# A change to a kernel

A Trainium2 kernel in raw Bass. Each change is traced through the code before it is run; then its result is given, and at the end why.

## The inputs

From the reference program:

~~~python
D_MODEL = 1024
BATCH = 1
SEQ = 512
DEPTH = 1
DEC_BATCH = 8
DEC_SEQ = 1
PAST_LEN = 2048
PAGE_SIZE = 128
HEAD_DIM = 64
GDN_HEADS = 8
FOX_HEADS = 8
GDN_WIDTH = GDN_HEADS * HEAD_DIM
FOX_WIDTH = FOX_HEADS * HEAD_DIM
MIX_WIDTH = GDN_WIDTH + FOX_WIDTH
CONV_WIDTH = 4
GDN_CHUNK = 64
FOX_BLOCK = 128
PROJ_SPLITS = (GDN_WIDTH, GDN_WIDTH, GDN_WIDTH, GDN_WIDTH, GDN_HEADS, GDN_HEADS, FOX_WIDTH, FOX_WIDTH, FOX_WIDTH, FOX_HEADS)
PROJ_WIDTH = 4 * GDN_WIDTH + 2 * GDN_HEADS + 3 * FOX_WIDTH + FOX_HEADS
PEER_HEADS = 8
N_KEYS = 128
N_EXPERTS = N_KEYS * N_KEYS
PEER_TOPK = 16
PEER_DK_HALF = 128
PEER_BLOCK = 256
N_MOD = 6
EPS = 1e-6
kernel_name = 'hymba_gdn_fox_peer_adaln_step'
~~~

The reference program's inputs, by name, type and shape:

~~~text
x_prompt: float32 [1, 512, 1024]
x_sample: float32 [8, 1, 1024]
cache_k: float32 [1, 160, 128, 8, 64]
cache_v: float32 [1, 160, 128, 8, 64]
cache_logf: float32 [1, 160, 128, 8]
state_conv: float32 [1, 8, 3, 1536]
state_delta: float32 [1, 8, 8, 64, 64]
page_table: int32 [8, 16]
c_prompt: float32 [1, 1024]
c_sample: float32 [8, 1024]
w_mod: float32 [1, 1024, 6144]
b_mod: float32 [1, 6144]
w_in: float32 [1, 1024, 3608]
conv_w: float32 [1, 4, 1536]
a_log: float32 [1, 8]
dt_bias: float32 [1, 8]
gdn_norm_w: float32 [1, 64]
fox_fb: float32 [1, 8]
w_out: float32 [1, 1024, 1024]
peer_wq: float32 [1, 1024, 2048]
peer_subkeys: float32 [1, 8, 2, 128, 128]
peer_u: float32 [1, 16384, 1024]
peer_v: float32 [1, 16384, 1024]
final_norm_w: float32 [1024]
~~~

## The kernel

This version passes the check below. Parts that the changes do not touch are left out, as marked.

~~~python
from contextlib import ExitStack
from dataclasses import dataclass
import concourse.bass as bass
from concourse import mybir
F32 = mybir.dt.float32
U32 = mybir.dt.uint32
I32 = mybir.dt.int32
ALU = mybir.AluOpType
ACT = mybir.ActivationFunctionType
AXX = mybir.AxisListType.X
P = 128
D_MODEL, SEQ, NB = 1024, 512, 8
HEADS, HD = 8, 64
WID = HEADS * HD
PAGES = 16
KT = D_MODEL // P
TILES = SEQ // P
TOK = SEQ + NB
CONV = 3 * WID
TAPS = 4
NEXP, NKEY, TOPK, PH = 16384, 128, 16, 8
# ... lines 22 to 27 left out
LATE = 1
# ... lines 29 to 44 left out
def hybrid_decoder_step(nc, a, o):
    ctx = ExitStack()
    with ctx:
        sems = {}
        def S(name):
            if name not in sems:
                sems[name] = ctx.enter_context(nc.semaphore(name))
            return sems[name]
        def sb(name, shape, dt=F32):
            return ctx.enter_context(nc.sbuf_tensor(name, shape, dt))
        def dram(name, shape):
            return nc.dram_tensor(name, shape, F32, kind="Internal").ap()
        ident = sb("ident", [P, P])
# ... lines 58 to 65 left out
        HT = sb("HT", [P, KT, TOK])
        MV = sb("MV", [P, 4, D_MODEL])
        RQ64 = sb("RQ64", [P, 328])
        R1 = sb("R1", [P, 14336])
        R2 = sb("R2", [P, 14700])
        banks = [ctx.enter_context(nc.psum_tensor(f"bank{i}", [P, 512], F32)) for i in range(8)]
        def part(_t, _at, _n, /, **dims):
            v = _t[:, _at:_at + _n]
            if not dims:
                return v
            names = list(dims)
            return v.rearrange(f"row ({' '.join(names)}) -> row {' '.join(names)}", **{k: dims[k] for k in names[1:]})
        GT = part(R1, 0, 6144, t=TILES, c=CONV)
        GZ = [part(R1, 6144 + (t + 3) % TILES * WID, WID) for t in range(TILES)]
# ... lines 80 to 136 left out
        PVA = part(small, 896, 32, b=NB, j=4)
        W = [part(R2, n * 4096, 4096, k=KT, n=512) for n in range(2)]
# ... lines 139 to 145 stand in the diff
        X1 = part(R1, 8320, 2048, n=2, d=D_MODEL)
        LB = [[part(R2, b * 3584 + i * 512, 512, m=4, c=P) for i in range(7)] for b in range(2)]
# ... lines 148 to 155 left out
        def gates_of(i):
            return GZ[i] if i < LATE else LATE_GATES
        H2 = [part(R2, 10240, 1024), MV[:, 3, :]]
        HS2 = part(R2, 12652, 1024)
# ... lines 160 to 168 stand in the diff
        V16 = part(R1, 10880, 32, p=2, n=16)
        I16 = R1[:, 10912:10944].bitcast(U32).rearrange("q (p n) -> q p n", p=2)
        IF = part(R1, 10944, 32, p=2, n=16)
# ... lines 172 to 197 left out
        def h2_rows(t):
            return H2[t % 2] if t < TILES else HS2[0:NB, :]
        def x1_rows(t):
            return X1[:, t % 2, :] if t < TILES else XS1[0:NB, :]
# ... lines 202 to 217 left out
        SS = small[:, 540:560]
# ... lines 219 to 239 left out
        CWN = small[0:48, 896:1024]
# ... lines 241 to 253 left out
        mod_d = dram("mod_d", [9, 6 * D_MODEL])
        scs_d = dram("scs_d", [NB, 2048])
        pick_d = dram("pick_d", [2, NB * PH, TOPK])
        gt_d = dram("gt_d", [TILES, P, CONV])
        gz_d = dram("gz_d", [TILES, P, WID])
        pools = {"A": [0, 1, 2], "V": [3], "D": [4, 5, 6, 7]}
        taken = {"A": 0, "V": 0, "D": 0}
        job_of = {}
        newest = [None]
        last_job = []
        def take_bank(job, pool):
            n = taken[pool]
            taken[pool] += 1
            size = len(pools[pool])
            b = pools[pool][n % size]
            if n >= size:
                nc.tensor.wait_ge(S(f"bank{b}_free"), n // size)
            job_of[job] = (b, n // size + 1)
            newest[0] = job
            return banks[b]
        def full_bank(eng, job):
            b, use = job_of[job]
            eng.wait_ge(S(f"bank{b}_full"), use)
            return banks[b]
        def job_done(eng, job):
            b, use = job_of[job]
            eng.wait_ge(S(f"bank{b}_full"), use)
        def job_read(eng, job):
            b, use = job_of[job]
            eng.wait_ge(S(f"bank{b}_free"), use)
        def full(job):
            return S(f"bank{job_of[job][0]}_full")
        def free(job):
            return S(f"bank{job_of[job][0]}_free")
# ... lines 288 to 298 left out
        before = [next((m for m in range(n - 1, -1, -1) if slot_of[m] == slot_of[n]), None) for n in range(len(chunks))]
# ... lines 300 to 322 left out
            w_parts += [(tile, "wo", c) for c in range(2)] + [(tile, "wq", c) for c in range(4)]
# ... lines 324 to 337 left out
        STEPS = 16
        UNITS = TILES * PH
# ... lines 340 to 364 left out
        def nth_norm(name):
            return 5 + NORMS.index(name)
        def nth_h2(t):
            return 5 + t
        SAMPLES = UNITS
        units = list(range(28)) + [SAMPLES] + list(range(28, UNITS))
        steps_ = [(n, s_) for n in units for s_ in range(NB if n == SAMPLES else STEPS)]
        at_step = {step_: g for g, step_ in enumerate(steps_)}
        AHEAD, BEHIND = 3, 2
        events = range(len(steps_) + BEHIND)
        def step_at(e):
            return steps_[e] if 0 <= e < len(steps_) else (None, None)
# ... lines 377 to 385 left out
        def _(pe):
            def mm(out, lhsT, rhs, start=True, stop=True, sem=None, **k):
                i = nc.tensor.matmul(out, lhsT, rhs, start=start, stop=stop, **k)
                if sem is not None:
                    i.then_inc(sem, 1)
                return i
            def tr(out, in_, sem=None):
                n = in_.shape[0]
                i = nc.tensor.transpose(out, in_, ident[0:n, 0:n])
                if sem is not None:
                    i.then_inc(sem, 1)
# ... lines 397 to 403 left out
            pe.wait_ge(S("silu_c"), 1)
            b = take_bank("cT", "A")
# ... lines 406 to 412 stand in the diff
                b = take_bank(("mod", j), "D")
                for k in range(KT):
# ... lines 415 to 419 left out
            def mod_spread(j):
                pe.wait_ge(S("mod_row"), 4 * j + 4)
                b = take_bank(("mp", j), "A")
                for g in range(4):
                    mm(b[:, g * P:(g + 1) * P], ident[:, 32 * g:32 * g + 1].to_broadcast([P, P]), MR(j), sem=full(("mp", j)) if g == 3 else None)
                b = take_bank(("ms", j), "A")
                for g in range(4):
                    mm(b[0:NB, g * P:(g + 1) * P], ident[:, 32 * g + 1:32 * g + 9], MR(j), sem=full(("ms", j)) if g == 3 else None)
# ... lines 428 to 433 left out
            def first_turn(t):
                n = P if t < 4 else NB
                pe.wait_ge(S("h_ready"), t + 1)
# ... lines 437 to 631 left out
            def decay(i, hb):
                b = take_bank(("dec", i, hb), "D")
                for m, h in enumerate(range(hb, HEADS, 2)):
                    mm(b[:, m * P:(m + 1) * P], G[:, i, h:h + 1].to_broadcast([P, P]), upper[:, :],
                       sem=full(("dec", i, hb)) if m == 3 else None)
# ... lines 637 to 699 left out
            def state_step(i):
                b = take_bank(("dS", i), "D")
                for j in range(4):
                    mm(b[:, j * P:(j + 1) * P], delta(i).kG[:, j * P:(j + 1) * P], delta(i).VN[:, 2 * j:2 * j + 2, :].rearrange("p h d -> p (h d)"),
                       sem=full(("dS", i)) if j == 3 else None)
            def out_turn(i, half):
# ... lines 706 to 710 left out
                job = ("oT", i, half)
# ... lines 712 to 715 left out
            def mix_part(t, c, w, ks, last=None):
                n = P if t < 4 else NB
                job = ("wo", c, t)
# ... lines 719 to 754 left out
            def second_turn(t, half):
# ... lines 756 to 760 left out
                job = ("h2T", t, half)
# ... lines 762 to 764 left out
            def query_part(i, c, j, w, ks):
                n = P if i < TILES - 1 else P + NB
                job = ("qT", i, c, j)
# ... lines 768 to 772 left out
            def scores(i, c):
# ... lines 774 to 776 left out
                for j in range(4):
                    mm(b[:, j * P:(j + 1) * P], QT[:, c * 4 + j, 0:P], KEYT[:, c * 4 + j, :], sem=full(("score", i, c)) if j == 3 else None)
                if i == TILES - 1:
                    b = take_bank(("score", 4, c), "D")
                    for j in range(4):
                        mm(b[0:NB, j * P:(j + 1) * P], QT[:, c * 4 + j, P:P + NB], KEYT[:, c * 4 + j, :], sem=full(("score", 4, c)) if j == 3 else None)
# ... lines 783 to 798 left out
            def head_scores(h):
# ... lines 800 to 802 left out
                for x in range(2):
                    mm(b[:, x * P:(x + 1) * P], QT[:, 2 * h + x, 0:P], KEYT[:, 2 * h + x, :], sem=full(("score", 0, 0, h)) if x else None)
# ... lines 805 to 817 left out
            w = w_slot(pe, 0, "wq", 1)
            for j in range(4):
# ... lines 820 to 827 stand in the diff
                        if j == 4:
                            pe.wait_ge(S("sample_attention"), 1)
                    w = w_slot(pe, i, "wo", c) if q == 0 else W[w_parts.index((i, "wo", c)) % 2]
# ... lines 831 to 862 left out
            def sample_row(t, half):
                b = take_bank(("row", t, half), "D")
                mm(b[:, :], ident[0:NB, t:t + 1].to_broadcast([NB, P]), HS2[0:NB, half * 512:half * 512 + 512], sem=full(("row", t, half)))
# ... lines 866 to 868 left out
            def value_step(g, n, s_):
                t, h = divmod(n, PH)
                k = n * STEPS + s_
# ... lines 872 to 878 stand in the diff
                mm(hi[:, :], DG[:, k % 4, :], UV[g % UN][:, 1536:2048], first, last, S("v_used"))
            def value_pair(g, n, s_):
                t, h = divmod(n, PH)
                k = n * STEPS + s_
# ... lines 883 to 889 stand in the diff
                for bank, at in ((lo, 1024), (hi, 1536)):
                    for b in range(2):
                        mm(bank[64 * b:64 * b + 64, :], DGH[:, (k + b) % 4, :], UV[(g + b) % UN][:, at:at + 512], first, last,
                           S("v_used") if bank is hi else None)
            def sample_step(g, t):
                pe.wait_ge(S("weights"), g + 1)
                if t == 0:
                    take_bank(("ys", 0), "D")
                    take_bank(("ys", 1), "D")
                pe.wait_ge(S(f"uv_in{g % UN}"), 16 * (g // UN + 1))
                for half in range(2):
                    mm(banks[job_of["ys", half][0]][0:NB, :], AM[:, t * 8:t * 8 + 8], UV[g % UN][:, 1024 + half * 512:1536 + half * 512], t == 0, t == NB - 1,
                       S("v_used") if half else None)
            for e in events:
                g = e - BEHIND
                n, s_ = step_at(g)
                if n == SAMPLES:
                    sample_step(g, s_)
                elif n is not None and n >= PAIRED * PH:
# ... lines 909 to 914 stand in the diff
                    sample_row(t, half)
                if step_at(e) == (26, 2):
                    pe.wait_ge(S("picks_in"), 32)
                    b = take_bank("ixT", "D")
                    tr(b[:, 0:8], EISF[0:NB, :])
                    tr(b[:, 8:16], GTS[0:NB, :], full("ixT"))
# ... lines 921 to 927 stand in the diff
            act.wait_ge(S("cT_ready"), 1)
            nc.scalar.sem_inc(free("cT"), 1)
            b = full_bank(act, "cwT")
            A(small[:, 72:120], b[:, 0:48], ACT.Copy).then_inc(free("cwT"), 1)
            def first_root(t):
                n = P if t < 4 else NB
                act.wait_ge(S("sumsq"), t + 1)
                A(SS[0:n, 5 + t:6 + t], SS[0:n, t:t + 1], ACT.Sqrt, scale=1.0 / D_MODEL, bias=EPSB[0:n, :]).then_inc(S("root"), 1)
            def first_turned(t):
                n = P if t < 4 else NB
                for half in range(2):
                    b = full_bank(act, ("hT", t, half))
                    A(HT[:, half * 4:half * 4 + 4, t * P:t * P + n], b[:, 0:4 * n].rearrange("p (k n) -> p k n", k=4),
                      ACT.Copy).then_inc(S("hT_ready"), 1)
                    act.wait_ge(S("hT_ready"), 2 * t + half + 1)
                    act.sem_inc(free(("hT", t, half)), 1)
            first_root(0)
            for j in range(4):
                b = full_bank(act, ("mp", j))
                A(MV[:, j // 2, j % 2 * 512:j % 2 * 512 + 512], b[:, :], ACT.Copy).then_inc(S("mv_in"), 1)
                act.wait_ge(S("mv_in"), 2 * j + 1)
                act.sem_inc(free(("mp", j)), 1)
                b = full_bank(act, ("ms", j))
                A(MV[0:NB, 2 + j // 2, j % 2 * 512:j % 2 * 512 + 512], b[0:NB, :], ACT.Copy).then_inc(S("mv_in"), 1)
                act.wait_ge(S("mv_in"), 2 * j + 2)
                act.sem_inc(free(("ms", j)), 1)
            def sample_rows(job, col, func, scale=1.0):
                b = full_bank(act, job)
                for g in range(4):
                    A(PS[0:NB, col + g * P:col + (g + 1) * P], b[32 * g:32 * g + NB, 0:P], func, scale=scale).then_inc(S("sample_cols"), 1)
                    cols_done[0] += 1
                act.wait_ge(S("sample_cols"), cols_done[0])
                act.sem_inc(free(job), 1)
            cols_done = [0]
            for t in range(5):
                first_turned(t)
                if t < 4:
                    first_root(t + 1)
                    b = full_bank(act, ("fv", t))
                    A(VT[:, t, :], b[:, :], ACT.Copy).then_inc(free(("fv", t)), 1)
            sample_rows(("fq", 4), COL_FQ, ACT.Copy, HD ** -0.5)
            sample_rows(("fv", 4), COL_FV, ACT.Copy)
            for name, dst, scale, col in (("fq", FQ, HD ** -0.5, COL_FQ), ("fk", FK, 1.0, COL_FK)):
                if name == "fk":
                    sample_rows((name, 4), col, ACT.Copy, scale)
                for j in range(4):
                    b = full_bank(act, (name, j))
                    A(dst[:, j, :], b[:, :], ACT.Copy, scale=scale).then_inc(S(name + "_ready"), 1)
                    act.wait_ge(S(name + "_ready"), j + 1)
                    act.sem_inc(free((name, j)), 1)
            for t in range(4):
                b = full_bank(act, ("gz", t))
                A(GZ[t], b[:, :], ACT.Silu).then_inc(free(("gz", t)), 1)
# ... lines 981 to 1070 left out
            def solve_out(i, hb, lv):
# ... lines 1072 to 1074 left out
                A(delta(i).BATCH[hb][0], b[:, :].rearrange("p (m c) -> p m c", m=4), ACT.Copy,
                  scale=1.0 if i < LATE else -1.0).then_inc(free(("T", i, hb, lv)), 1)
            def corrected(i, hb, lv, name):
                b = full_bank(act, (name, i, hb, lv))
                A(delta(i).BATCH[hb][3 if name == "X" else 4], b[:, :].rearrange("p (m c) -> p m c", m=4),
                  ACT.Copy).then_inc(free((name, i, hb, lv)), 1)
            def keys_out(i):
                b = full_bank(act, ("wt", i))
                A(delta(i).WT, b[:, :].rearrange("p (j c) -> p j c", j=4), ACT.Copy).then_inc(free(("wt", i)), 1)
            def values_out(i):
                b = full_bank(act, ("vn", i))
                A(delta(i).VN, b[:, :].rearrange("p (h d) -> p h d", h=8), ACT.Copy).then_inc(free(("vn", i)), 1)
# ... lines 1087 to 1104 left out
            def root(name, t):
                n = P if t < 4 else NB
                act.wait_ge(S("sumsq"), nth_norm(name) + 1)
                A(SS[0:n, 5 + t:6 + t], SS[0:n, t:t + 1], ACT.Sqrt, scale=1.0 / D_MODEL, bias=EPSB[0:n, :]).then_inc(S("root"), 1)
            def second_turned(t, half):
# ... lines 1110 to 1112 left out
                A(HT[:, half * 4:half * 4 + 4, t * P:t * P + n], b[:, 0:4 * n].rearrange("p (k n) -> p k n", k=4),
                  ACT.Copy).then_inc(free(("h2T", t, half)), 1)
            def halves(t):
                low, high = h2_rows(t)[0:64], h2_rows(t)[64:P]
                act.wait_ge(S("h_ready"), nth_h2(t) + 1)
                job_done(act, ("h2T", t, 1))
                if t:
                    act.wait_ge(S("dots"), at_step[t * PH - 1, STEPS - 1] + 1)
                A(H2HIGH[64:P], high, ACT.Copy).then_inc(S("half_rows"), 1)
                A(H2HIGH[0:64], high, ACT.Copy).then_inc(S("half_rows"), 1)
                act.wait_ge(S("half_rows"), 3 * t + 2)
                A(high, low, ACT.Copy).then_inc(S("half_rows"), 1)
            def query_out(i, c, j):
                b = full_bank(act, ("qT", i, c, j))
                if i and j == 0:
                    act.wait_ge(S("picked"), (i - 1) * PH + 2 * c + 2)
                n = P if i < TILES - 1 else P + NB
                A(QT[:, c * 4 + j, 0:n], b[:, 0:n], ACT.Copy).then_inc(free(("qT", i, c, j)), 1)
            def scores_out(i, c):
                b = full_bank(act, ("score", i, c))
# ... lines 1133 to 1142 stand in the diff
                b = full_bank(act, ("key", q))
                A(KEYT[:, q * 4:q * 4 + 4, :], b[:, :].rearrange("p (b n) -> p b n", b=4), ACT.Copy).then_inc(free(("key", q)), 1)
# ... lines 1145 to 1149 left out
            def diagonal(g):
# ... lines 1151 to 1155 left out
                if k >= 4:
                    act.wait_ge(S("v_used"), at_step[divmod(k - 4, STEPS)] + 1)
                dst, ones_ = (DGH, FOLD) if n < PAIRED * PH else (DG, ident[:, :])
                A(dst[:, k % 4, :], ones_, ACT.Copy, scale=AG[:, n % 4, s_:s_ + 1]).then_inc(S("diagonal"), 1)
            def gelu(q):
# ... lines 1161 to 1169 left out
                for x in range(s_, s_ + 2):
                    if n == SAMPLES:
                        A(AM[:, 9 * x:9 * x + 1], DOTS[:, x:x + 1], ACT.Copy, scale=GTT[:, x:x + 1]).then_inc(S("weights"), 1)
                    else:
                        gate = (GATS if n < PAIRED * PH else GAT)[:, n % 4, x:x + 1]
                        A(AG[:, n % 4, x:x + 1], AG[:, n % 4, x:x + 1], ACT.Copy, scale=gate).then_inc(S("weights"), 1)
                diagonal(2 * q)
                diagonal(2 * q + 1)
            def head_scores_out(h):
                b = full_bank(act, ("score", 0, 0, h))
                A(QT[:, 2 * h:2 * h + 2, 0:P], b[:, 0:256].rearrange("p (b n) -> p b n", b=2), ACT.Copy).then_inc(free(("score", 0, 0, h)), 1)
# ... lines 1181 to 1190 left out
            def sample_mix(c):
                b = full_bank(act, ("wo", c, 4))
                for g in range(4):
                    at = c * 512 + g * P
                    A(HS2[0:NB, at:at + P], b[32 * g:32 * g + NB, 0:P], ACT.Copy).then_inc(S("sample_mix"), 1)
                act.wait_ge(S("sample_mix"), 4 * c + 4)
                act.sem_inc(free(("wo", c, 4)), 1)
# ... lines 1198 to 1225 left out
                elif kind == "oT":
                    out_turned(i, 0)
# ... lines 1228 to 1237 stand in the diff
                    gates(n + 1)
                if n is not None and n % PH == 2 and PH < n < SAMPLES and s_ == 9:
                    root(f"f{n // PH - 1}", n // PH - 1)
# ... lines 1241 to 1251 left out
        def _(dve):
            V = nc.vector
            count = [0]
            def step(ins):
                count[0] += 1
                ins.then_inc(S("dve_steps"), 1)
            def settle():
                dve.wait_ge(S("dve_steps"), count[0])
# ... lines 1260 to 1263 left out
            V.tensor_tensor(ident[:, :], E, C, ALU.is_equal).then_inc(S("ident_ready"), 1)
# ... lines 1265 to 1305 left out
                V.tensor_tensor(out, out, sh, ALU.add).then_inc(S("h_ready"), 1)
# ... lines 1307 to 1688 left out
            def state_update(i):
# ... lines 1690 to 1701 left out
                dve.sem_inc(S("state"), 2)
            dve.wait_ge(S("decays"), 3)
            dve.wait_ge(S("values_read"), 16)
            dve.sem_inc(S("sq_free"), 1)
            for i in range(LATE):
# ... lines 1707 to 1711 left out
                for lv in range(7):
# ... lines 1713 to 1721 left out
                    if i == 0:
                        if 2 <= lv <= 4:
                            norm_scale(lv - 1)
                        if 1 <= lv <= 3:
# ... lines 1726 to 1728 left out
                            dve.sem_inc(S("sq_free"), 1)
# ... lines 1730 to 1737 left out
                sample_heads_at(z)
                sample_values_at(z)
# ... lines 1740 to 1745 stand in the diff
                if t == 4:
                    x, h, sh, sc = x.rearrange("p (k c) -> p k c", k=KT), h.rearrange("p (k c) -> p k c", k=KT), SH2S, SC2S
                norm_apply(nth_norm(name), x, h, sh, sc, squares_of(t, n))
            def mix_out(t, c):
                n, g1 = (P, G1) if t < 4 else (NB, G1S)
                cs = slice(c * 512, (c + 1) * 512)
                if c == 0:
                    if t < 4:
                        dve.wait_ge(S(f"x_in{t % 2}"), (48, 32)[t % 2] + 16 * (t // 2 + 1))
# ... lines 1755 to 1761 stand in the diff
                    step(V.tensor_tensor(tmp, tmp, g1[0:n, cs], ALU.mult))
                    settle()
                else:
                    b = full_bank(dve, ("wo", c, t))
                    V.tensor_tensor(tmp, b[0:n, :], g1[0:n, cs], ALU.mult).then_inc(free(("wo", c, t)), 1)
                    job_read(dve, ("wo", c, t))
                step(V.tensor_tensor(x, x, tmp, ALU.add))
                if t == 0:
# ... lines 1770 to 1776 left out
                    else:
                        V.scalar_tensor_tensor(tmp, x, 1.0, x, ALU.mult, ALU.mult, accum_out=SS[:, 0:1]).then_inc(S("sumsq"), 1)
                        dve.wait_ge(S("sumsq"), nth_norm("p0") + 1)
# ... lines 1780 to 1783 left out
            def norm_halves():
                h, r = h2_rows(0), SS[:, 5:6]
                dve.wait_ge(S("root"), nth_norm("p0") + 1)
                step(V.reciprocal(r, r))
                settle()
# ... lines 1789 to 1795 stand in the diff
            dve.wait_ge(S("iota"), 3)
            step(V.tensor_copy(IOTA16, IOTAI))
            step(V.tensor_tensor(FOLD, ident[:, 0:64], ident[:, 64:P], ALU.add))
# ... lines 1799 to 1801 left out
            def picks(n, src, fv, eix, paired=False, split=False):
# ... lines 1803 to 1824 left out
                for rnd in range(2):
# ... lines 1826 to 1831 left out
                    if rnd == 0 and split:
                        yield from experts(rows, n, eix, paired, 0, 8)
                        settle()
                        dve.sem_inc(S("first_picks"), 1)
# ... lines 1836 to 1864 left out
            def prompt_picks(n):
# ... lines 1866 to 1871 left out
                dve.sem_inc(S("picked"), 1)
                yield
            def sample_picks():
# ... lines 1875 to 1878 left out
                dve.sem_inc(S("sample_picks"), 1)
# ... lines 1880 to 1885 left out
            def dot(g):
                n, s_ = steps_[g]
                if n % PH == s_ == 0 and n < UNITS:
                    if n < PAIRED * PH:
                        dve.wait_ge(S("half_rows"), 3 * (n // PH) + 3)
                    else:
                        dve.wait_ge(S("h_ready"), nth_h2(n // PH) + 1)
# ... lines 1893 to 1898 left out
                else:
                    V.scalar_tensor_tensor(u, u, 1.0, H2HIGH if s_ % 2 and n < PAIRED * PH else H2[n // PH % 2], ALU.mult, ALU.mult, accum_out=DOT[:, n % 4, s_:s_ + 1]).then_inc(S("dots"), 1)
            def gate_scale(n):
# ... lines 1902 to 1907 left out
                else:
                    for a_, b in blocks:
                        dst, src_ = slice(64 * a_, 64 * a_ + 64), slice(64 * b, 64 * b + 64)
                        step(V.tensor_scalar(GATS[dst, x, b:16:2], GAT[src_, x, a_:16:2], SUMG[src_, x:x + 1], None, ALU.mult))
# ... lines 1912 to 1923 stand in the diff
                step(V.tensor_tensor(y, y, x1_rows(t), ALU.add))
                settle()
                V.scalar_tensor_tensor(x1_rows(t), y, 1.0, y, ALU.mult, ALU.mult, accum_out=SS[0:n, t:t + 1]).then_inc(S("sumsq"), 1)
            def out_rows(t):
                return H2[t % 2] if t < TILES else HS2[0:NB, :]
            def finish(t):
                n, y = (P if t < 4 else NB), out_rows(t)
# ... lines 1931 to 1937 stand in the diff
                settle()
                V.tensor_scalar(GT64[0:64], GT64[0:64], SUM64[0:64], None, ALU.mult).then_inc(S("sample_picks"), 1)
            def sample_indices():
# ... lines 1941 to 1944 left out
                job_read(dve, "ixT")
# ... lines 1946 to 1962 stand in the diff
                elif kind == "tokens":
# ... lines 1964 to 2023 left out
        def _(pool):
# ... lines 2025 to 2028 left out
            T = nc.gpsimd.tensor_tensor
            n = [0]
            def step(ins):
                n[0] += 1
                ins.then_inc(S("pool_steps"), 1)
                pool.wait_ge(S("pool_steps"), n[0])
# ... lines 2035 to 2076 left out
            def mask(i, hb, lv):
# ... lines 2078 to 2084 left out
                T(M, AT, level[:, lv:lv + 1, :].to_broadcast([P, 4, P]), ALU.mult).then_inc(S(f"level{hb}"), 1)
# ... lines 2086 to 2090 left out
            def gather(g):
# ... lines 2092 to 2098 left out
                if g >= UN:
                    pool.wait_ge(S("v_used"), g - UN + 1)
                idx = IXT[:, s_:s_ + 1] if n == SAMPLES else EIX[:, n % 4, s_:s_ + 1]
                nc.gpsimd.indirect_dma_start(UV[g % UN], None, a["peer_uv"][0], bass.IndirectOffsetOnAxis(ap=idx, axis=0)).then_inc(S(f"uv_in{g % UN}"), 16)
# ... lines 2103 to 2110 left out
        def _(sp):
            def load(dst, src, sem, **k):
                sp.dma_start(dst, src, **k).then_inc(S(sem), 16)
            stored = {}
            def store(dst, src, sem):
                sp.dma_start(dst, src, allow_slow_non_contiguous=src.shape[-1] == 1).then_inc(S(sem), 16)
# ... lines 2117 to 2123 stand in the diff
                    job_done(sp, last_job[before[n]])
                load(slot(name), src, f"ring{slot_of[n]}_loaded")
# ... lines 2126 to 2136 left out
            def x_load(t):
                if t >= 2:
                    sp.wait_ge(S("h_ready"), t - 1)
# ... lines 2140 to 2238 left out
            for sem in ("samp_out", "samples_out"):
                sp.wait_ge(S(sem), stored[sem])
# ... lines 2241 to 2254 left out
            for sem in ("samp_out", "samples_out"):
                sp.wait_ge(S(sem), stored[sem])
            sp.sem_inc(S("psbuf_free"), 1)
# ... lines 2258 to 2264 left out
            def value_pages(n):
# ... lines 2266 to 2275 left out
                if q == 0:
                    if b >= 2:
# ... lines 2278 to 2284 stand in the diff
            for z in range(LEVELS_END):
                if z - 2 in MOD_AT[3:]:
# ... lines 2287 to 2296 left out
                    if max(0, value_turn(n) - (3 if n < 16 else 2)) == z:
                        value_pages(n)
# ... lines 2299 to 2306 stand in the diff
                load(LATE_TOKENS, gt_d[i], "late_in")
                load(LATE_GATES, gz_d[i], "late_in")
# ... lines 2309 to 2311 left out
            def weights_in(m):
                i, name, c = w_parts[m]
                if m >= 2:
                    pi, pname, pc = w_parts[m - 2]
                    job_done(sp, ("qT", pi, pc, 3) if pname == "wq" else ("wo", pc, rows_of(pi)[-1]))
                load(W[m % 2], {"wo": w_out, "wq": wq}[name][:, :, c * 512:(c + 1) * 512], f"w{m % 2}_loaded")
# ... lines 2318 to 2324 stand in the diff
            weights_in(0)
            job_done(sp, ("pt", 7))
            load(KN, a["peer_subkeys"][0].rearrange("h p n c -> n (h p) c"), "keys_in")
            weights_in(1)
# ... lines 2329 to 2336 stand in the diff
            def post_slot(i, kind, c=0, j=0, q=0):
                if kind == "wo" and j == rows_of(i)[-1] and q == 3:
                    weights_in(w_parts.index((i, "wo", c)) + 2)
                elif kind == "wq" and j == 3 and q == 1:
# ... lines 2341 to 2346 stand in the diff
                        weights_in(w_parts.index((i, "wo", c)))
                elif kind == "oT":
                    job_done(sp, ("oT", i, 0))
                    if i + 1 < TILES:
                        late_in(i + 1)
                    else:
                        load(G1S[0:NB], mod_d[1:9, 2 * D_MODEL:3 * D_MODEL], "g1_in")
                        tile_in(4)
                        for x, dst in enumerate((SH2S, SC2S)):
                            load(dst, mod_d[1:9, (3 + x) * D_MODEL:(4 + x) * D_MODEL].rearrange("b (k c) -> b k c", k=KT), "mv2_in")
                        sp.wait_ge(S("state"), 9)
                        for r_ in range(2):
# ... lines 2359 to 2365 stand in the diff
            for n in range(UNITS):
                for s_ in range(STEPS):
                    for slot_ in slots_at.get(n * STEPS + s_, ()):
                        post_slot(*slot_)
                    if n > PH and n % PH == 2 and s_ == 12:
                        tile_out(n // PH - 1)
                        if n // PH + 1 < TILES:
# ... lines 2373 to 2379 stand in the diff
                        sp.wait_ge(S("sample_picks"), 2)
                        store(pick_d[0], EI64[0:64], "picks_out")
                        store(pick_d[1], GT64[0:64], "picks_out")
# ... lines 2383 to 2388 stand in the diff
            sp.wait_ge(S("y_ready"), 5)
            store(o["y_prompt"][0, 3 * P:4 * P, :], H2[1], "y_out")
            for sem, n in stored.items():
                sp.wait_ge(S(sem), n)
# ... lines 2393 to 2415 left out
~~~

## The check

Each version is built for the chip and then run in the instruction-level simulator with its race detector on. The run must end, and the outputs must be finite and agree with the reference within bounds. A version can fail by a data race, a semaphore race, a deadlock, NaN or inf, wrong values, a read of memory that it has not written, or a refusal by the build. The simulator fills memory that was never written with NaN and refuses most reads of bytes that still belong to an earlier tile.

## Change 1, to the kernel above

~~~diff
--- before.py
+++ after.py
@@ -139,7 +139,9 @@
         QT = part(R1, 0, 16 * (P + NB), b=16, t=P + NB)
         KEYT = part(R1, 2176, 2048, b=16, n=P)
         SH2, SC2 = part(R1, 4224, 1024), part(R1, 5248, 1024)
-        SCS = part(R1, 4224, 2048)
+        SCS = HT[0:NB, :, 0:2 * P]
+        ROWS, SHIFT, SCALE, GATE2, GAIN = HT[64:68, :, 0:P], 0, 1, 2, 3
+        GAINS = HT[0:NB, :, 0:P]
         G1 = part(R1, 6272, 1024)
         G1S = part(R1, 7296, 1024)
         G2S = G1S
@@ -160,9 +162,10 @@
         XS1 = part(R2, 13676, 1024)
         KN = part(SLOT2, 0, 2048, b=16, c=P)
         FLAT = RING[:, :, :].rearrange("p s n -> p (s n)")
-        UV = [part(FLAT, i * 2048, 2048) for i in range(6)] + [part(R1, 12288, 2048), part(R2, 8192, 2048)]
+        UV = [part(FLAT, i * 2048, 2048) for i in range(6)] + [part(R1, 12288, 2048), part(R2, 8192, 2048), part(R1, 4224, 2048),
+                                                          MV[:, 0:2, :].rearrange("p n d -> p (n d)")]
         UN = len(UV)
-        G2, H2HIGH, FW = MV[:, 0, :], MV[:, 1, :], MV[:, 2, :]
+        H2HIGH = MV[:, 2, :]
         FOLD = hide_q[:, 0:64]
         SX = part(R1, 10368, 256, p=2, n=P)
         CAND = R1[:, 10624:10880]
@@ -406,7 +409,7 @@
             for k in range(KT):
                 tr(b[:, k * 9:k * 9 + 9], SC9[0:9, k * P:(k + 1) * P], full("cT") if k == KT - 1 else None)
             b = take_bank("cwT", "A")
-            pe.wait_ge(S("conv_w_in"), 16)
+            pe.wait_ge(S("c_in"), 48)
             tr(b[:, 0:48], CWN, full("cwT"))
             def mod_chunk(j):
                 w = ring_ready(pe, f"mod{j}")
@@ -820,8 +823,17 @@
                 query_part(0, 1, j, w, range(KT))
             job_read(pe, ("key", 1))
             scores(0, 1)
+            def spread(job, r):
+                pe.wait_ge(S("rows_in"), 32)
+                for half in range(2):
+                    b = take_bank((*job, half), "D")
+                    for k in range(4):
+                        mm(b[:, k * P:(k + 1) * P], ident[64:68, 64 + r:65 + r].to_broadcast([4, P]), ROWS[:, 4 * half + k, :],
+                           sem=full((*job, half)) if k == 3 else None)
             def post_slot(i, kind, c=0, j=0, q=0):
-                if kind == "wo":
+                if kind == "rest" and c in (0, 1):
+                    spread(("shift" if c else "scale", i), SHIFT if c else SCALE)
+                elif kind == "wo":
                     if c == q == 0:
                         for half in range(2 if j < 4 else 1):
                             job_read(pe, ("oT", j, half))
@@ -872,7 +884,7 @@
                 lo, hi = banks[(t % 2) * 2], banks[(t % 2) * 2 + 1]
                 first, last = h == 0 and s_ == 0, h == PH - 1 and s_ == STEPS - 1
                 if first and t >= 2:
-                    pe.wait_ge(S("sums_taken"), t - 1)
+                    pe.wait_ge(S("sums_taken"), 2 * (t - 1))
                 pe.wait_ge(S(f"uv_in{g % UN}"), 16 * (g // UN + 1))
                 pe.wait_ge(S("diagonal"), k + 1)
                 mm(lo[:, :], DG[:, k % 4, :], UV[g % UN][:, 1024:1536], first, last)
@@ -883,7 +895,7 @@
                 lo, hi = banks[(t % 2) * 2], banks[(t % 2) * 2 + 1]
                 first, last = h == 0 and s_ == 0, h == PH - 1 and s_ == STEPS - 2
                 if first and t >= 2:
-                    pe.wait_ge(S("sums_taken"), t - 1)
+                    pe.wait_ge(S("sums_taken"), 2 * (t - 1))
                 for b in range(2):
                     pe.wait_ge(S(f"uv_in{(g + b) % UN}"), 16 * ((g + b) // UN + 1))
                 pe.wait_ge(S("diagonal"), k + 2)
@@ -909,6 +921,11 @@
                     value_step(g, n, s_)
                 elif n is not None and g % 2 == 0:
                     value_pair(g, n, s_)
+                m, x = step_at(e)
+                if m is not None and m % PH == 2 and m > PH and x in (5, 10):
+                    spread(("gain" if x == 10 else "gate2", m // PH - 1), GAIN if x == 10 else GATE2)
+                elif m == UNITS - 1 and x in (8, 10):
+                    spread(("gain" if x == 10 else "gate2", TILES - 1), GAIN if x == 10 else GATE2)
                 for slot_ in slots_of(e):
                     post_slot(*slot_)
                 for t, half in rows_at(e):
@@ -921,7 +938,7 @@
         @block.scalar
         def _(act):
             A = nc.scalar.activation
-            act.wait_ge(S("c_in"), 32)
+            act.wait_ge(S("c_in"), 48)
             A(SC9[0:9, :], C9[0:9, :], ACT.Silu).then_inc(S("silu_c"), 1)
             b = full_bank(act, "cT")
             A(small[:, 0:72], b[:, 0:72], ACT.Copy).then_inc(S("cT_ready"), 1)
@@ -1133,10 +1150,10 @@
                 A(QT[:, c * 4:c * 4 + 4, 0:P], b[:, :].rearrange("p (b n) -> p b n", b=4), ACT.Copy).then_inc(free(("score", i, c)), 1)
                 if i == TILES - 1:
                     b = full_bank(act, ("score", 4, c))
-                    A(SCS[0:NB, c * 512:(c + 1) * 512], b[0:NB, :], ACT.Copy).then_inc(free(("score", 4, c)), 1)
+                    A(SCS[:, 2 * c:2 * c + 2, :], b[0:NB, :].rearrange("p (k c) -> p k c", k=2), ACT.Copy).then_inc(free(("score", 4, c)), 1)
             out_turned(0, 0)
             out_turned(4, 0)
-            act.wait_ge(S("spilled"), 16 * (TILES - LATE))
+            act.wait_ge(S("spilled"), 32 * (TILES - LATE))
             act.wait_ge(S("sumsq"), nth_norm("p0") + 1)
             A(SS[:, 5:6], SS[:, 0:1], ACT.Sqrt, scale=1.0 / D_MODEL, bias=SS[:, 11:12]).then_inc(S("root"), 1)
             for q in range(4):
@@ -1228,10 +1245,21 @@
             def sample_row(t, half):
                 b = full_bank(act, ("row", t, half))
                 A(H2B[:, t, half * 512:half * 512 + 512], b[:, :], ACT.Copy).then_inc(free(("row", t, half)), 1)
+            def sums_copied(t):
+                act.wait_ge(S("v_used"), at_step[(t + 1) * PH - 1, STEPS - 1] + 1)
+                for half in range(2):
+                    A(H2[t % 2][:, half * 512:(half + 1) * 512], banks[(t % 2) * 2 + half][:, :], ACT.Copy).then_inc(S("sums_taken"), 1)
             for e in events:
                 n, s_ = step_at(e)
                 if n is not None and n % PH == s_ == 0 and 0 < n < PAIRED * PH:
                     halves(n // PH)
+                if n is not None and n % PH == 2 and PH < n < SAMPLES and s_ == 4:
+                    sums_copied(n // PH - 1)
+                if (n, s_) == (UNITS - 1, 9):
+                    act.wait_ge(S("y_out"), 16 * (TILES - 1))
+                    for half in range(2):
+                        b = full_bank(act, ("gate2", TILES - 1, half))
+                        A(H2[0][:, half * 512:(half + 1) * 512], b[:, :], ACT.Copy).then_inc(free(("gate2", TILES - 1, half)), 1)
                 if e % 2 and n is not None:
                     gelu(e // 2)
                 if n is not None and n + 1 < UNITS and s_ == 6:
@@ -1740,6 +1768,23 @@
             settle()
             job_read(dve, ("pt", 7))
             V.tensor_copy(HT[:, 4:8, SEQ:TOK], PVA.rearrange("p b j -> p j b")).then_inc(S("sample_attention"), 1)
+            def norm_tile(t):
+                x, h, r = x1_rows(t), h2_rows(t), SS[:, 5 + t:6 + t]
+                dve.wait_ge(S("root"), nth_norm(f"p{t}") + 1)
+                step(V.reciprocal(r, r))
+                settle()
+                for c in range(2):
+                    cs = slice(c * 512, (c + 1) * 512)
+                    b = full_bank(dve, ("scale", t, c))
+                    V.scalar_tensor_tensor(h[:, cs], x[:, cs], r, b[:, :], ALU.mult, ALU.mult).then_inc(free(("scale", t, c)), 1)
+                for c in range(2):
+                    cs = slice(c * 512, (c + 1) * 512)
+                    b = full_bank(dve, ("shift", t, c))
+                    job_read(dve, ("scale", t, c))
+                    V.tensor_tensor(h[:, cs], h[:, cs], b[:, :], ALU.add).then_inc(free(("shift", t, c)), 1)
+                for c in range(2):
+                    job_read(dve, ("shift", t, c))
+                dve.sem_inc(S("h_ready"), 1)
             def norm_second(name, t):
                 n = P if t < 4 else NB
                 x, h, sh, sc = x1_rows(t), h2_rows(t), SH2[0:n], SC2[0:n]
@@ -1755,7 +1800,7 @@
                     if t in (2, 3):
                         dve.wait_ge(S("y_out"), 16 * (t - 1))
                     if t == 4:
-                        dve.wait_ge(S("g1_in"), 32)
+                        dve.wait_ge(S("g1_in"), 48)
                 tmp, x = h2_rows(t)[:, cs], x1_rows(t)[:, cs]
                 if t == 4:
                     job_read(dve, ("wo", c, t))
@@ -1789,7 +1834,7 @@
                 for c, sem in enumerate((S("first_half"), S("h_ready"))):
                     cs = slice(c * 512, (c + 1) * 512)
                     V.scalar_tensor_tensor(h[:, cs], h[:, cs], r, SH2[:, cs], ALU.mult, ALU.add).then_inc(sem, 1)
-            dve.wait_ge(S("g1_first"), 16)
+            dve.wait_ge(S("g1_in"), 16)
             mix_out(0, 0)
             mix_out(0, 1)
             norm_halves()
@@ -1912,12 +1957,21 @@
                 settle()
                 dve.sem_inc(S("gates_scaled"), 1)
             def sums_out(t):
-                dve.wait_ge(S("g2_in"), 32)
+                if t < TILES - 1:
+                    dve.wait_ge(S("sums_taken"), 2 * t + 2)
+                    for half in range(2):
+                        b = full_bank(dve, ("gate2", t, half))
+                        y = H2[t % 2][:, half * 512:(half + 1) * 512]
+                        V.tensor_tensor(y, y, b[:, :], ALU.mult).then_inc(free(("gate2", t, half)), 1)
+                    for half in range(2):
+                        job_read(dve, ("gate2", t, half))
+                    return
                 dve.wait_ge(S("v_used"), at_step[(t + 1) * PH - 1, STEPS - 1] + 1)
                 for half in range(2):
-                    step(V.tensor_tensor(H2[t % 2][:, half * 512:(half + 1) * 512], banks[(t % 2) * 2 + half][:, :], G2[:, half * 512:(half + 1) * 512], ALU.mult))
-                settle()
-                dve.sem_inc(S("sums_taken"), 1)
+                    cs = slice(half * 512, (half + 1) * 512)
+                    job_read(dve, ("gate2", t, half))
+                    step(V.tensor_tensor(H2[t % 2][:, cs], banks[(t % 2) * 2 + half][:, :], H2[0][:, cs], ALU.mult))
+                settle()
             def residual(t):
                 n, y = (P if t < 4 else NB), out_rows(t)
                 settle()
@@ -1931,7 +1985,18 @@
                 dve.wait_ge(S("root"), nth_norm(f"f{t}") + 1)
                 step(V.reciprocal(SS[0:n, 5 + t:6 + t], SS[0:n, 5 + t:6 + t]))
                 settle()
-                V.scalar_tensor_tensor(y, y, SS[0:n, 5 + t:6 + t], FW[0:n], ALU.mult, ALU.mult).then_inc(S("y_ready"), 1)
+                if t == 4:
+                    dve.wait_ge(S("rows_in"), 48)
+                    y = y.rearrange("p (k c) -> p k c", k=KT)
+                    V.scalar_tensor_tensor(y, y, SS[0:n, 5 + t:6 + t], GAINS, ALU.mult, ALU.mult).then_inc(S("y_ready"), 1)
+                    return
+                for half in range(2):
+                    b = full_bank(dve, ("gain", t, half))
+                    cs = slice(half * 512, (half + 1) * 512)
+                    V.scalar_tensor_tensor(y[:, cs], y[:, cs], SS[0:n, 5 + t:6 + t], b[:, :], ALU.mult, ALU.mult).then_inc(free(("gain", t, half)), 1)
+                for half in range(2):
+                    job_read(dve, ("gain", t, half))
+                dve.sem_inc(S("y_ready"), 1)
             def sample_gates():
                 dve.wait_ge(S("sample_exp"), 1)
                 step(V.reciprocal(SUM64[0:64], SUM64[0:64]))
@@ -1946,17 +2011,19 @@
                 settle()
                 dve.sem_inc(S("sample_gates"), 1)
             def sample_sums():
-                dve.wait_ge(S("g2_in"), 48)
+                dve.wait_ge(S("g1_in"), 64)
                 dve.wait_ge(S("v_used"), at_step[SAMPLES, NB - 1] + 1)
                 for half in range(2):
                     cs = slice(half * 512, (half + 1) * 512)
-                    step(V.tensor_tensor(HS2[0:NB, cs], banks[job_of["ys", half][0]][0:NB, :], G2S[0:NB, cs], ALU.mult))
+                    V.tensor_tensor(HS2[0:NB, cs], banks[job_of["ys", half][0]][0:NB, :], G2S[0:NB, cs], ALU.mult).then_inc(free(("ys", half)), 1)
+                for half in range(2):
+                    job_read(dve, ("ys", half))
             def post_slot(i, kind, c=0, j=0, q=0):
                 if kind == "wo" and q == 3:
                     mix_out(j, c)
                 elif kind == "rest":
                     if c == 1:
-                        norm_second(f"p{i}", i)
+                        norm_tile(i)
                     elif c == 3 and i == TILES - 1:
                         dve.wait_ge(S("mv2_in"), 64)
                         norm_second("p4", 4)
@@ -2117,7 +2184,7 @@
                 stored[sem] = stored.get(sem, 0) + 16
             load(C9[0:1, :], a["c_prompt"], "c_in")
             load(C9[1:9, :], a["c_sample"], "c_in")
-            load(CWN, a["conv_w"][0].rearrange("j (b c) -> (j b) c", c=P), "conv_w_in")
+            load(CWN, a["conv_w"][0].rearrange("j (b c) -> (j b) c", c=P), "c_in")
             def chunk(n):
                 name, src = chunks[n]
                 if before[n] is not None:
@@ -2278,7 +2345,7 @@
                         job_done(sp, ("pv", b - 2))
                     load(VNEW[:, (b % 2) * 512:(b % 2) * 512 + 512], o["v_sample"][0, b:b + 1, 0].rearrange("b h d -> b (h d)"), f"vnew_in{b % 2}")
             for t in range(LATE, TILES):
-                store(gz_d[t], GZ[t], "gates_out")
+                store(gz_d[t], GZ[t], "spilled")
             def tokens_out(t):
                 sp.wait_ge(S("normed"), t + 1)
                 store(gt_d[t], GT[:, t, :], "spilled")
@@ -2299,8 +2366,8 @@
                 if z == FOX_STEPS:
                     for sem in ("mod_out0", "mod_out1"):
                         sp.wait_ge(S(sem), 256)
-                    sp.wait_ge(S("gates_out"), 16 * (TILES - LATE))
-                    load(G1, mod_d[0:1, 2 * D_MODEL:3 * D_MODEL].to_broadcast([P, D_MODEL]), "g1_first")
+                    sp.wait_ge(S("spilled"), 16 * (TILES - LATE))
+                    load(G1, mod_d[0:1, 2 * D_MODEL:3 * D_MODEL].to_broadcast([P, D_MODEL]), "g1_in")
                 if z in (37, 38):
                     tokens_out(z - 36)
             def late_in(i):
@@ -2318,7 +2385,7 @@
             tokens_out(3)
             job_done(sp, ("vn", 0))
             tile_in(0)
-            sp.wait_ge(S("spilled"), 16 * (TILES - LATE))
+            sp.wait_ge(S("spilled"), 32 * (TILES - LATE))
             for i, dst in enumerate((SH2, SC2)):
                 load(dst, mod_d[0:1, (3 + i) * D_MODEL:(4 + i) * D_MODEL].to_broadcast([P, D_MODEL]), "mv2_in")
             job_done(sp, ("dS", 0))
@@ -2329,8 +2396,6 @@
             sp.wait_ge(S("gdn_out"), 1)
             job_done(sp, ("oT", 3, 1))
             tile_in(1)
-            load(G2, mod_d[0:1, 5 * D_MODEL:6 * D_MODEL].to_broadcast([P, D_MODEL]), "g2_in")
-            load(FW, a["final_norm_w"].rearrange("(o d) -> o d", o=1).to_broadcast([P, D_MODEL]), "g2_in")
             late_in(LATE)
             for m in range(2, 4):
                 weights_in(m)
@@ -2341,6 +2406,10 @@
                     m = w_parts.index((i, "wq", c)) + 2
                     if m < len(w_parts) and (w_parts[m][0] == i or w_parts[m][0] < LATE):
                         weights_in(m)
+                elif kind == "tokens" and i == 1 and c == 0:
+                    job_done(sp, ("qT", 0, 3, 3))
+                    load(ROWS[0:3], mod_d[0:1, 3 * D_MODEL:6 * D_MODEL].rearrange("o (r k c) -> (o r) k c", r=3, k=KT), "rows_in")
+                    load(ROWS[3:4], a["final_norm_w"].rearrange("(o k c) -> o k c", o=1, k=KT), "rows_in")
                 elif kind == "dS":
                     job_done(sp, ("dS", i))
                     for c in range(2):
@@ -2359,7 +2428,7 @@
                             store(o["delta_prompt"][0, 0].rearrange("(j a) d e -> a d j e", a=2)[r_], ST[r_ * HD:r_ * HD + HD, :, r_ * HD:r_ * HD + HD], "results_out")
                 elif kind == "turn" and c == 4 and j == 0:
                     sp.wait_ge(S("h_ready"), nth_h2(4) + 1)
-                    load(G2S[0:NB], mod_d[1:9, 5 * D_MODEL:6 * D_MODEL], "g2_in")
+                    load(G2S[0:NB], mod_d[1:9, 5 * D_MODEL:6 * D_MODEL], "g1_in")
             def tile_out(t):
                 sp.wait_ge(S("y_ready"), t + 1)
                 store(o["y_prompt"][0, t * P:(t + 1) * P, :], H2[t % 2], "y_out")
@@ -2373,7 +2442,7 @@
                             tile_in(n // PH + 1)
                     if n == 22 and s_ == 8:
                         job_read(sp, ("score", 4, 3))
-                        store(scs_d, SCS[0:NB, :], "picks_out")
+                        store(scs_d.rearrange("b (k c) -> b k c", k=KT), SCS, "picks_out")
                         sp.wait_ge(S("picks_out"), 16)
                         load(P64[0:64].rearrange("p a n -> p (a n)"), scs_d.rearrange("b (h x) -> (b h) x", h=PH), "scores_in")
                     if n == 25 and s_ == 10:
@@ -2383,6 +2452,7 @@
                         sp.wait_ge(S("picks_out"), 48)
                         load(EISF[0:NB], pick_d[0].rearrange("(b h) k -> b (h k)", h=PH), "picks_in")
                         load(GTS[0:NB], pick_d[1].rearrange("(b h) k -> b (h k)", h=PH), "picks_in")
+                        load(GAINS, a["final_norm_w"].rearrange("(o k c) -> o k c", o=1, k=KT).to_broadcast([NB, KT, P]), "rows_in")
                     if n == 29 and s_ == 12:
                         sp.wait_ge(S("y_ready"), 4)
                         store(o["y_sample"][:, 0, :], HS2[0:NB, :], "results_out")
~~~

### Trace

1. The hunks in order.
- `SCS` moves to `HT[0:NB, :, 0:2P]`; `ROWS` (partitions 64-67) and `GAINS` (0-7) also live in HT.
- UV gains R1 4224..6272 and `MV[:, 0:2]`; `UN` becomes 10; `H2HIGH` becomes `MV[:, 2]`; `G2` and `FW` go.
- `conv_w_in` folds into `c_in`, with waits of 48.
- PE gains `spread`, run in "rest" slots and in units 10, 18, 26 and 31.
- `sums_taken` waits double.
- ACT: the `SCS` copy is reshaped, `spilled` becomes 96, and `sums_copied` and a gate2 copy are added.
- DVE: `norm_tile`, `g1_in` 48 and 16, `sums_out`, `finish`, and `sample_sums` with `free`.
- SP: `gates_out` becomes `spilled`, `g1_first` and `g2_in` become `g1_in`, and `rows_in` loads are added.

2. `SCS` shape. HT[0:8, 8, 0:256] holds 8*256 = 2048 per row. For c=0 the copy fills k 0,1, and for c=3 it fills k 6,7, each 2*256 = 512, matching the bank. The store views `scs_d` as b, 8, 256 in the same order, so the flat order is kept.

3. Who else owns HT columns 0..255? They hold tiles 0 and 1, among others. The sample scores are taken at i = 3, after tiles 1 and 2 have been queried, and ACT's wait on that bank follows those matmuls. Tile 3 and the samples sit at 384..519. The `SCS` overwrite is ordered. `GAINS` is loaded at n = 25, after SP has waited `picks_out` 16 and later 48, so the `SCS` store has finished reading.

4. `ROWS`. Is HT[64:68, :, 0:128] still being read when loaded? The load is preceded by `job_done(sp, ("qT", 0, 3, 3))`, the last query of tile 0; TensorE finishes matmuls in issue order, so earlier reads are over. Whether the "tokens", 1, 0 slot comes late enough that SP does not block a weight load needed by that job depends on slot lines left out. The printed lines show no cycle.

5. `spread` values. Rows 0..2 are mod_d columns 3072, 4096 and 5120: shift, scale, gate; row 3 is the final norm. `ident[64:68, 64+r:65+r]` has its one on partition 64+r, so the broadcast gives row r on 128 partitions. Half 0 takes k 0..3 and half 1 takes k 4..7, 512 columns, one bank. Both operands start at partition 64 with K=4, which is a legal row tile. Any added one in scale lies in the mod lines left out; whether DVE altered SC2 after loading it is also unseen.

6. `rows_in`. The two ROWS loads give 32 and GAINS gives 48. PE waits for 32: can GAINS stand in for a ROWS load? It is issued at n = 25, after sample scores that need PE to have passed its first spreads, so 32 was already met. DVE waits for 48, the total.

7. `c_in`: three loads, 48, and both waits ask for all three. A wait at 32 would have been ambiguous; none is printed.

8. `spilled`. Three gz stores give 48 and tokens 1, 2, 3 give 48 more. The later waits ask for 32*3 = 96, the total. The wait for 48 at `z == FOX_STEPS` is exact only if tokens 1 and 2 (z 37, 38) have not been issued yet. In the body the wait stands before `if z in (37, 38)`, so any FOX_STEPS up to 37 is closed. Its value is left out; the level steps that follow the attention fit that order.

9. `g1_in`. G1 gives 16. The old t == 4 wait was 32 with one printed G1S load, so `tile_in(4)`, whose body is omitted and whose x no other printed wait covers, accounts for the other 16. The new count is G1 16, G1S and sample x 48, G2S 64. Can the wait for 16 be met by G1S? That load comes after `oT` of tile 3, whose delta work follows DVE's first mix. G2S waits for `h_ready` of the samples, after DVE passed 48. Every value is unambiguous.

10. New UV slots. UV[8] is R1 4224..6271, the bytes of SH2 and SC2; KEYT ends at 4224 and G1 starts at 6272. The last reader is `norm_halves` for tile 0, since tiles 1..3 now use PSUM. Gather 8 needs indices of unit 0, derived from that normalised tile, so it comes later. UV[9] is `MV[:, 0:2]`: G2 and the old H2HIGH have left, and the first-norm rows were consumed long before. H2HIGH at MV[:, 2] does not touch H2[1] at MV[:, 3]. Reuse waits `v_used` g-9, and DVE's in-place dot precedes that use.

11. `norm_tile`. Each half is x*r*scale, freeing its bank; the add waits `job_read` of scale, which also orders the write of h; then shift is joined before `sem_inc(h_ready)`. That is one increment per tile, as the counts 5 + t need. Each instruction has one PSUM input. `settle()` follows the reciprocal. Four D banks hold scale and shift; PE takes the first two at "rest" 0, and all four are freed by DVE at "rest" 1.

12. `sums_copied`. For t = 0 ACT waits `v_used` of unit 7, step 15, then copies banks 0, 1 into H2[0], giving 2. DVE waits 2t + 2 = 2. PE for t = 2 waits 2, and for t = 3 waits 4. Unit 7's value matmuls imply that its dots, which read H2[0], are done. DVE then multiplies by gate2 and joins both `free` values before the residual. Could it lock? At (10, 4) ACT's `sums_copied` waits only for unit 7's `v_used`, and PE reaches (10, 5) with diagonals from ACT's event 3. The printed neighbours, root at 9 and tile out at 12, fit a DVE sums step before the root.

13. Last tile. ACT waits `y_out` 48, the three earlier tiles, before writing H2[0]; tile 2's store is thereby complete. The fourth store waits `y_ready` 5, so 48 is exact. DVE waits gate2's `free`, then multiplies banks 2, 3 by H2[0] into H2[1]; `settle()` closes it.

14. D pool tail. Sample sums used to leave their two banks unfreed. They now increment `free` and DVE joins both, so gate2 and gain of tile 3 can take the rotation. gate2 of tile 3 is freed by ACT, and gain by `finish`. `finish(4)` multiplies [8, 8, 128] by GAINS of the same shape, both starting at partition 0.

15. Weighing. No printed line breaks. The riskiest new access is the ROWS load over HT, closed by `job_done(sp, ("qT", 0, 3, 3))`. Next are the shared `spilled` count of 48, which rests on FOX_STEPS, and the slot order around SP's new wait. The forecast is a pass, with a possible hang or semaphore race as the remainder.

Verdict before the run: it passes the check (chance of passing: 69 in 100).

### Result

The version deadlocked.

~~~text
DeadlockException: Deadlock detected!
simulate(): machine quiescent with 7 timeline(s) still parked — deadlock:
  Core 0: DVE is stuck at I-15346 (TensorScalarPtr, kernel.py:1996): bank4_full (Sem108) is 113 and must be >= 114. Everything found on this core that adds to it has run; PE I-6483 (Matmult, kernel.py:391) is the last in program order.
  Core 0: PL is stuck at I-21690 (EventSemaphore, just after kernel.py:2169): barrier_Pool_Activation_PE_DVE_SP_gather (Sem96) is 2 and must be >= 4. SP I-21687 (Drain) would add 1, but comes 7 instructions after I-21665, where SP is stuck; 1 more instruction would add to it.
  Core 0: PE is stuck at I-21684 (EventSemaphore, just after kernel.py:391): barrier_Pool_Activation_PE_DVE_SP_release (Sem97) is 0 and must be >= 1. PL I-21691 (EventSemaphore) would add 4, but comes 1 instruction after I-21690, where PL is stuck.
  Core 0: SP is stuck at I-21665 (DMACopy, kernel.py:2183): y_ready (Sem242) is 4 and must be >= 5. DVE I-15351 (EventSemaphore, just after kernel.py:1996) would add 1, but comes 2 instructions after I-15346, where DVE is stuck.
  Core 0: ACT is stuck at I-21682 (EventSemaphore, just after kernel.py:1125): barrier_Pool_Activation_PE_DVE_SP_release (Sem97) is 0 and must be >= 1. PL I-21691 (EventSemaphore) would add 4, but comes 1 instruction after I-21690, where PL is stuck.
~~~

## Trying a fix

DVE stops in `finish` on the first gain half of tile 3: `bank4_full` is 113, 114 is needed, and PE has run every matmul that adds to it. `take_bank` counts each job as one use, but the jobs `("ys", half)` increment only `v_used`, never `full`. After them come two gate2 jobs, then two gain jobs, so in a rotation of four the gain halves reuse the ys banks, each one increment short. The change's last-tile `spread` calls set this off; its new `free` increments supplied only half of the handshake. SP's missing `y_ready` follows from DVE. A repair can add one `full` per ys bank before its next user. `sample_sums` suits: DVE has joined the final `v_used`, and `free` comes after. Both halves need it.

~~~diff
--- before.py
+++ after.py
@@ -2016,4 +2016,5 @@
                 for half in range(2):
                     cs = slice(half * 512, (half + 1) * 512)
+                    dve.sem_inc(full(("ys", half)), 1)
                     V.tensor_tensor(HS2[0:NB, cs], banks[job_of["ys", half][0]][0:NB, :], G2S[0:NB, cs], ALU.mult).then_inc(free(("ys", half)), 1)
                 for half in range(2):
~~~

Each ys bank now gets one `full` and one `free`, so the first gain half finds 114 and the second is mended alike. The new increment follows the last ys matmul and precedes the `free` that PE awaits before the gain matmuls, so it cannot stand in for their completion; earlier counted increments precede it too. The remaining risk is a wrong value or race in the tail that the deadlock hid. A pass is more likely. Chance of passing: 82 in 100.

The patched version passed the check.

The run confirms that the missing `full` uses of the two `ys` banks caused the stop, and no tail fault followed; the patched version was not run on a chip. The patch cures the fault and gives up nothing of the change: DVE had already waited for `v_used` where it now adds the counts. That no other D job is taken between the `ys` jobs and the last `gate2` jobs rests on left-out lines, such as `rows_at`; the stop at `bank4_full`, one short, and the passing run agree with it. The second half's increment was not tested alone.

## Why change 1 failed

The rule comes from the code: `full_bank` waits for the use number that `take_bank` has given, so every job taken from a pool owes its bank one `full`, even a job whose reader waits on another semaphore. Before the change the debt was harmless: `sample_sums` waits on `v_used`, and no later printed D job depends on those counts. A chip would hang too: the wait cannot be satisfied, which the Trainium skill's page on debugging hangs lists as a usual cause.

The trace in hindsight. Step 14 went wrong. It reads "They now increment `free` and DVE joins both, so gate2 and gain of tile 3 can take the rotation", and so checks only half of the bank protocol. The printed `mm` in `sample_step` passes `S("v_used") if half else None`, with no `full`, while `job_of[job] = (b, n // size + 1)` counts the use regardless.

Step 13 relied on the `free` of the last tile's `gate2`; that job sits on the other two banks, which is why it got through. Step 15's "No printed line breaks" is therefore false. The remainder it left for a hang was tied to SP's slot order, which is not this cause. The patched version passed with the new counts of `spilled`, `g1_in` and `rows_in` as they were.

To carry over. When a change adds jobs after the former last user of a rotating bank pool, check for each bank that a new job reuses that every earlier use of it adds the one `full` and the one `free` that the new job's waits count, including a use whose own reader waits on another semaphore.
